# A change to a kernel

A Trainium2 kernel in Tile. Each change is traced through the code before it is run; then its result is given, and at the end why.

## The inputs

From the reference program:

~~~python
D_MODEL = 1024
BATCH = 1
SEQ = 1024
DEPTH = 1
CHUNK = 64
CONV_CH = D_MODEL // 2
CONV_WIDTH = 31
RET_HEADS = 8
RET_DV = (D_MODEL // 2) // RET_HEADS
RET_DK = RET_DV // 2
D_MIX = CONV_CH + RET_HEADS * RET_DV
N_MEM = 256
XATTN_HEADS = 4
XATTN_HEAD_DIM = D_MODEL // XATTN_HEADS
D_FF = 4 * D_MODEL
ROPE_BASE = 10000.0
EPS = 1e-6
IN_SPLITS = (CONV_CH, CONV_CH, RET_HEADS * RET_DK, RET_HEADS * RET_DK, RET_HEADS * RET_DV, RET_HEADS * RET_DV)
D_IN = sum(IN_SPLITS)
GRID_W = 64
CTX_LEN = 256
N_HEADS = 8
N_KV_HEADS = 2
HEAD_DIM = 64
GQA_GROUP = N_HEADS // N_KV_HEADS
ATT_WIDTH = N_HEADS * HEAD_DIM
KV_WIDTH = N_KV_HEADS * HEAD_DIM
CONV_WIDTH_2 = D_MODEL - ATT_WIDTH
CONV_GROUPS = 8
CONV_K = 3
WINDOW = 128
BLOCK = 128
ROPE_THETA = 10000.0
N_EXPERTS = 16
EC_CAPACITY_FACTOR = 2
D_EXPERT = 1024
IN_WIDTH = ATT_WIDTH + 2 * KV_WIDTH + 3 * CONV_WIDTH_2
_drawn_inputs = setup_inputs
def setup_inputs(seed=0):
    out = dict(first_inputs(seed))
    for name, value in second_inputs(seed + 1).items():
        if name != "x":
            out[name + "_2"] = value
    return out
def setup_inputs(seed=0):
    import zlib
    import numpy as np
    out = dict(_drawn_inputs(seed))
    spreads = {}
    factors = {'norm_mix_w': 2.868,
     'conv_b': 3.204,
     'conv_ln_w': 5.297,
     'conv_ln_b': 6.616,
     'ret_gn_w': 6.232,
     'norm_xattn_w': 8.0,
     'norm_mem_w': 8.0,
     'norm_mlp_w': 3.073,
     'ctx_2': 3.867,
     'b_ada_2': 4.615,
     'sink_2': 8.0,
     'g_ffn_2': 3.066}
    for name, (base, spread) in spreads.items():
        noise = np.random.default_rng([zlib.crc32(name.encode()), seed]).standard_normal(out[name].shape)
        drawn = base * np.exp(spread * noise) if base else spread * noise
        out[name] = __import__('jax').numpy.asarray(drawn.astype(out[name].dtype))
    for name, factor in factors.items():
        out[name] = (out[name] * factor).astype(out[name].dtype)
    return out
~~~

## The kernel

This version passes the check below. Parts that the changes do not touch are left out, as marked.

~~~python
import math
from contextlib import ExitStack
import numpy as np
import concourse.bass as bass
import concourse.tile as tile
from concourse import mybir
from concourse._compat import with_exitstack
F32 = mybir.dt.float32
F32R = mybir.dt.float32r
BF = mybir.dt.bfloat16
I32 = mybir.dt.int32
U32 = mybir.dt.uint32
AF = mybir.ActivationFunctionType
OP = mybir.AluOpType
AX = mybir.AxisListType
EPS = 1e-6
MLP_CHUNKS = [2, 2] + [4] * 7
D = 1024
S = 1024
HALF = 512
NEG = -1.0e30
INV_FREQ = [1.0, 0.5623413324356079, 0.3162277638912201, 0.17782793939113617,
            0.10000000149011612, 0.05623413249850273, 0.03162277489900589,
            0.017782794311642647, 0.009999999776482582, 0.005623413249850273,
            0.003162277629598975, 0.0017782794311642647, 0.0010000000474974513,
            0.000562341301701963, 0.0003162277571391314, 0.00017782794020604342]
@with_exitstack
def tile_kernel(ctx: ExitStack, tc: tile.TileContext, d, out, stop=None, dbg=None):
    nc = tc.nc
    pe, act, dve, pool = nc.tensor, nc.scalar, nc.vector, nc.gpsimd
    cst = ctx.enter_context(tc.tile_pool(name="cst", bufs=1))
    sb = ctx.enter_context(tc.tile_pool(name="sb", bufs=1))
    psum = ExitStack()
    ps = [psum.enter_context(tc.tile_pool(name="psA", bufs=1, space=bass.MemoryType.PSUM))]
    def new_psum(name):
        psum.close()
        ps[0] = psum.enter_context(tc.tile_pool(name=name, bufs=1, space=bass.MemoryType.PSUM))
    ctx.callback(psum.close)
    dr = ctx.enter_context(tc.tile_pool(name="dr", bufs=1, space=bass.MemoryType.DRAM))
    cnt = [0]
    def nm(s):
        cnt[0] += 1
        return f"{s}_{cnt[0]}"
    def R(i, shape, dt=F32, name="r"):
        return sb.tile(shape, dt, tag=f"R{i}", bufs=1, name=nm(name))
    def T(i, shape, dt=F32, name="t"):
        return sb.tile(shape, dt, tag=f"T{i}", bufs=1, name=nm(name))
    def B(i, name="b"):
        return ps[0].tile([128, 512], F32, tag=f"B{i}", bufs=1, name=nm(name))
    class Ring:
        def __init__(self, items):
            self.items, self.n = list(items), 0
        def __call__(self):
            self.n += 1
            return self.items[(self.n - 1) % len(self.items)]
    tn = {}
    def tiny(shape, role=None, ring=32):
        n = tn.get(role, 0)
        tn[role] = n + 1
        return sb.tile(shape, F32, tag=f"y{role or ''}{n % ring}", bufs=1, name=nm("y"))
    ident = cst.tile([128, 128], F32, name="ident")
    with tc.high_priority(offset=4500):
        nc.sync.dma_start(ident, d["ident"])
    small = cst.tile([128, 216], F32, name="small")
    with tc.high_priority(offset=4000):
        nc.sync.dma_start(small, d["small"])
    kc = cst.tile([128, 40], F32, name="kc")
    nc.sync.dma_start(kc, d["kconst"])
    convw = small[:, 0:124].rearrange("p (c w) -> p c w", c=4)
    convb = small[:, 124:128]
    convw2 = small[:, 128:140].rearrange("p (c w) -> p c w", c=4)
    cvec = small[:, 140:156]
    g_in, g_x, g_mlp, g_mem, g_mix, g_ffn = (small[:, 156 + 8 * i:164 + 8 * i] for i in range(6))
    g_ret, ln_w, ln_b = (small[:, 204 + 4 * i:208 + 4 * i] for i in range(3))
    zeta = kc[:, 0:8]
    xi = kc[:, 8:16]
    g128 = kc[:, 16:18]
    hmask = kc[:, 18:22]
    invf = kc[:, 22:38]
    def bcast(t, src, n):
        nc.sync.dma_start(t, bass.AP(tensor=src.tensor, offset=src.offset, ap=[[0, 128], [1, n]]))
        return t
    def bc(i, src, n=1024):
        return bcast(R(i, [128, n], name="bc"), src, n)
    def split(hi, lo, src):
        act.activation(hi, src, AF.Copy)
        dve.tensor_sub(lo, src, hi.bitcast(F32))
    raw_ring = [Ring([("raw", i) for i in range(3)])]
    w_ring = [Ring(range(5))]
    def raw_unit(src):
        pre, i = raw_ring[0]()
        raw = sb.tile([128, 1024], F32, tag=f"{pre}{i}", bufs=1, name=nm("raw"))
        nc.sync.dma_start(raw, src)
        return raw
    def wunits(src, i0, n, ahead=1500):
        res = []
        with tc.high_priority(offset=ahead):
            for u in range(i0, i0 + n):
                raw = raw_unit(src[u])
                w = sb.tile([128, 2, 1024], F32R, tag=f"W{w_ring[0]()}", bufs=1, name=nm("w"))
                split(w[:, 0, :], w[:, 1, :], raw)
                res.append(w)
        return res
    def mm3(out_, l, r, first, last):
        pe.matmul(out_, l[0], r[0], start=first, stop=False)
        pe.matmul(out_, l[0], r[1], start=False, stop=False)
        pe.matmul(out_, l[1], r[0], start=False, stop=last)
    def tm_part(p, lhs, units, k0, first, last):
        n = 2 * len(units)
        for k in range(n):
            w = units[k // 2]
            o = (k % 2) * 512
            mm3(p, lhs(k0 + k), (w[:, 0, o:o + 512], w[:, 1, o:o + 512]), first and k == 0, last and k == n - 1)
    def tm_block(p, lhs, units):
        tm_part(p, lhs, units, 0, True, True)
    def fm_block(p, unit, rhs, n=512):
        for k in range(8):
            mm3(p[:, :n], (unit[:, 0, k * 128:(k + 1) * 128], unit[:, 1, k * 128:(k + 1) * 128]),
                rhs(k), k == 0, k == 7)
    def rsqrt_of(ss, scale, n=1, eps=EPS):
        v = tiny([128, n])
        dve.tensor_scalar(v, ss, scale, eps, op0=OP.mult, op1=OP.add)
        s = tiny([128, n])
        act.activation(s, v, AF.Sqrt)
        r = tiny([128, n])
        dve.reciprocal(r, s)
        a = tiny([128, n])
        dve.tensor_mul(a, r, r)
        dve.tensor_mul(a, a, v)
        dve.tensor_scalar(a, a, -0.5, 1.5, op0=OP.mult, op1=OP.add)
        r2 = tiny([128, n])
        dve.tensor_mul(r2, r, a)
        return r2
    junk = cst.tile([128, 1024], BF, name="junk")
    def sumsq(x):
        ss = tiny([128, 1])
        act.activation(junk, x, AF.Square, accum_out=ss)
        return ss
    def row_rstd(x):
        return rsqrt_of(sumsq(x), 1.0 / D)
    def unit_rows(x):
        dve.tensor_scalar(x, x, row_rstd(x), None, op0=OP.mult)
        return x
    def scaled(dst, x, r, gain):
        dve.scalar_tensor_tensor(dst, x, r, gain, op0=OP.mult, op1=OP.mult)
        return dst
    tmod = Ring([4, 5, 7])
    def evac_split(hi, lo, p, gain=None, shift=None):
        if gain is None:
            act.activation(hi, p, AF.Copy)
            dve.tensor_sub(lo, p, hi.bitcast(F32))
        elif shift is None:
            act.activation(hi, p, AF.Copy, scale=gain)
            dve.scalar_tensor_tensor(lo, p, gain, hi.bitcast(F32), op0=OP.mult, op1=OP.subtract)
        else:
            n = p.shape[-1]
# ... lines 157 to 160 left out
    def col(c, k):
        return None if c is None else c[:, k:k + 1]
    def to_fm(xs, regs, banks, name="hT", gain=None, shift=None):
        res = []
        for k, reg in enumerate(regs):
            p = B(banks(), "ptT")
            for j, x in enumerate(xs):
                pe.transpose(p[:, j * 128:(j + 1) * 128], x[:, k * 128:(k + 1) * 128], ident)
            h = R(reg, [128, 2, 512], F32R, name=name)
            evac_split(h[:, 0, :], h[:, 1, :], p, col(gain, k), col(shift, k))
            res.append(h)
        return res
    def fm_pairs(xs, regs, banks, gain, shift=None):
        res = []
        for kp in range(4):
            p = B(banks(), "ptP")
            for kk in range(2):
                for j, x in enumerate(xs):
                    o = kk * 256 + j * 128
                    k = 2 * kp + kk
# ... lines 181 to 187 left out
        return res
    def pair_rhs(hP, sl):
        def f(k):
            h = hP[k // 2]
            return (h[:, k % 2, 0, sl], h[:, k % 2, 1, sl])
        return f
    def fm_one(x, regs, banks, parts=(0, 1), res=None, gain=None, shift=None):
        res = {} if res is None else res
        for kp in parts:
            p = B(banks(), "pt1")
            for kk in range(4):
                k = 4 * kp + kk
                pe.transpose(p[:, kk * 128:(kk + 1) * 128], x[:, k * 128:(k + 1) * 128], ident)
            h = R(regs[kp], [128, 2, 512], F32R, name="x1T")
            if gain is None:
                evac_split(h[:, 0, :], h[:, 1, :], p)
            else:
                f = T(tmod(), [128, 512], name="mod")
                for kk in range(4):
                    k, cs_ = 4 * kp + kk, rows(kk)
                    act.activation(f[:, cs_], p[:, cs_], AF.Identity, scale=col(gain, k), bias=col(shift, k))
                dve.tensor_copy(h[:, 0, :], f)
                dve.tensor_sub(h[:, 1, :], f, h[:, 0, :].bitcast(F32))
            res[kp] = h
        def f(k):
            h = res[k // 4]
            o = (k % 4) * 128
            return (h[:, 0, o:o + 128], h[:, 1, o:o + 128])
        return f, res
    def tile_of(hT, t):
        half, j = divmod(t, 4)
        def f(k):
            h = hT[half][k]
            return (h[:, 0, j * 128:(j + 1) * 128], h[:, 1, j * 128:(j + 1) * 128])
        return f
    def half_of(hT, half):
        def f(k):
            h = hT[half][k]
            return (h[:, 0, :], h[:, 1, :])
        return f
    def rows(t, n=1):
        return slice(t * 128, (t + n) * 128)
    def dbg_store(name, ap, src):
        if dbg is not None and name in dbg:
            nc.gpsimd.dma_start(dbg[name][ap], src)
    def load(t, src):
        nc.sync.dma_start(t, src)
        return t
    def store(dst, t):
        nc.sync.dma_start(dst, t)
    def dram(shape, name, dt=F32):
        return dr.tile(shape, dt, name=name)
    H = {0: list(range(0, 8)), 1: list(range(8, 16))}
# ... lines 241 to 244 left out
    for half in range(2):
        with tc.high_priority(offset=4000 if half == 0 else 0):
            xs = [load(R([17, 18, 19, 20, 24, 25, 26, 27][half * 4 + j], [128, 1024], name="x"), x_d[rows(half * 4 + j), :])
                  for j in range(4)]
            hT[half] = to_fm([unit_rows(x) for x in xs], H[half], pt, gain=g_in)
    xs = [unit_rows(load(R(28 + j, [128, 1024], name="mem"), d["mem"][rows(j), :])) for j in range(2)]
    memT = fm_pairs(xs, [16, 22, 23, 32], pt, g_mem)
    pos_i = cst.tile([128, 8], I32, name="pos_i")
    load(pos_i, d["positions"])
    posf = cst.tile([128, 8], F32, name="posf")
# ... lines 255 to 259 left out
    TWO_PI = 2 * math.pi
# ... lines 261 to 263 left out
    MAGIC = 12582912.0
    def turns(k, a, unit):
        dve.tensor_scalar(k, a, 1.0 / (TWO_PI * unit), MAGIC, op0=OP.mult, op1=OP.add)
        dve.tensor_scalar(k, k, MAGIC, unit, op0=OP.subtract, op1=OP.mult)
    def less(a, k, c):
        dve.scalar_tensor_tensor(a, k, -c, a, op0=OP.mult, op1=OP.add)
    turns(k1, ang, 1024.0)
    less(ang, k1, C1)
# ... lines 272 to 276 left out
    less(ang, k2, C3)
    dve.tensor_scalar(a2_, ang, math.pi / 2, None, op0=OP.add)
    turns(k2, a2_, 1.0)
    less(a2_, k2, C1)
# ... lines 281 to 290 left out
    for c in range(4):
        ua, ub = wunits(d["w_in_fm"], 2 * c, 2)
        for half in range(2):
            sl = slice(half * HALF, (half + 1) * HALF)
            p = B(pm(), "cb")
            fm_block(p, ub, half_of(hT, half))
# ... lines 297 to 301 left out
            dve.tensor_mul(uh, p, sg)
            store(u_d[c][:, sl], uh)
    with tc.high_priority(offset=-3000):
        for c in range(4):
            uc = load(R(17 + c % 2, [128, 1024], name="u"), u_d[c])
            yc = R(19 + c % 2, [128, 1024], name="y")
            dve.tensor_scalar(yc, uc, convw[:, c, 30:31], convb[:, c:c + 1], op0=OP.mult, op1=OP.add)
            for s in range(1, 31):
                dve.scalar_tensor_tensor(yc[:, s:], uc[:, :1024 - s], convw[:, c, 30 - s:31 - s], yc[:, s:],
                                         op0=OP.mult, op1=OP.add)
            store(y_d[c], yc)
    qr_d = [dram([128, 2, 512], f"qr_{t}") for t in range(8)]
    v_d = [dram([128, 512], f"v_{t}") for t in range(8)]
    yr_d = [dram([128, 512], f"yr_{t}") for t in range(8)]
    uni = wunits(d["w_in_tm"], 4, 4)
    for t in range(8):
# ... lines 318 to 322 left out
        A = T(4 + 2 * (t % 2), [128, 512], name="rotA")
# ... lines 324 to 328 left out
        A = A.rearrange("p (g h f) -> p g h f", g=16, h=2)
# ... lines 330 to 336 left out
    def v_tile(t):
        p = B(pv_ring(), "v")
        tm_block(p, tile_of(hT, t), uv)
        r2 = T(tr2(), [128, 512], name="vt")
        act.activation(r2, p, AF.Copy)
        store(v_d[t], r2)
    M = load(R(21, [128, 8, 128], name="M"), d["decay"].rearrange("p (h i) -> p h i", h=8))
# ... lines 344 to 347 left out
    def retention(t):
# ... lines 349 to 358 left out
        qkT = qkTs[0][:, t % 2, :]
        act.activation(qkT, p, AF.Copy)
        for hh in range(4):
            hs = slice(32 * hh, 32 * hh + 32)
            act.activation(qbd[hs, :, hh, :], p[hs, 0:256].rearrange("p (b i) -> p b i", b=2), AF.Copy)
        PT = []
        for b in range(2):
# ... lines 366 to 371 left out
        for b in range(2):
# ... lines 373 to 377 left out
            for r in range(2):
                act.activation(yF[64 * r:64 * r + 64, 2 * b:2 * b + 2, :], pv[64 * r:64 * r + 64, :, r, :], AF.Copy)
        p = B(2, "yT")
        for q in range(4):
# ... lines 382 to 394 left out
        if t < 7:
# ... lines 396 to 403 left out
            p4 = p.rearrange("p (b h e) -> p b h e", b=2, h=4)
            for hh in range(4):
                hs = slice(32 * hh, 32 * hh + 32)
                act.activation(kvm[hs, :, hh, :], p4[hs, :, hh, :], AF.Copy)
            if t == 0:
                dve.tensor_copy(St, kvm.rearrange("p b h e -> p (b h e)"))
            else:
                for b in range(2):
                    vs = slice(b * 256, (b + 1) * 256)
                    dve.scalar_tensor_tensor(St[:, vs], St[:, vs], g128[:, b:b + 1], kvm[:, b].rearrange("p h e -> p (h e)"),
                                             op0=OP.mult, op1=OP.add)
        st = tiny([128, 8, 6], "bst", 1)
        mv = tiny([128, 8, 2], "bmv", 2)
# ... lines 417 to 421 left out
        for h in range(8):
            dve.tensor_scalar(yt[:, h, :], yt[:, h, :], mv[:, h, 0:1], r[:, h:h + 1], op0=OP.subtract, op1=OP.mult)
        ytf = yt.rearrange("p h e -> p (h e)")
        dve.tensor_mul(ytf, rg, ytf)
# ... lines 426 to 429 left out
    def rg_tile(t):
        p = B(pv_ring(), "rg")
        tm_block(p, tile_of(hT, t), ug)
        r2 = T(tr2(), [128, 512], name="rg")
        act.activation(r2, p, AF.Silu)
        store(qr_d[t][:, 1, :], r2)
# ... lines 436 to 442 left out
    H = {0: [0, 1, 2, 3, 8, 9, 10, 11], 1: [4, 5, 6, 7, 12, 13, 14, 15]}
    ptl = Ring([6, 7])
    zr = Ring([0, 1, 2, 3])
    def merged_ret(half):
        yr = [R(17 + 2 * half + i, [128, 2, 512], name="yr") for i in range(2)]
        for j in range(4):
            load(yr[j // 2][:, j % 2, :], yr_d[half * 4 + j])
        return to_fm([yr[j // 2][:, j % 2, :] for j in range(4)], H[half][:4], ptl, name="mT", gain=g_ret)
    def merged_conv(half):
# ... lines 452 to 456 left out
        for j in range(4):
            p = B(ptl(), "yc")
            for c in range(4):
                pe.transpose(p[:, c * 128:(c + 1) * 128], yh[c // 2][:, c % 2, rows(j)], ident)
# ... lines 461 to 465 left out
            z = R(zr(), [128, 512], name="z")
            dve.tensor_scalar(z, p, mv[:, 0:1], r, op0=OP.subtract, op1=OP.mult)
            zs.append(z)
        con = []
# ... lines 470 to 502 left out
    def add_out(src, units_src, act_T, tiles, dst_d, name, hxr):
        for nb in range(2):
            uni = wunits(units_src, 4 * nb, 4)
            cs = slice(nb * 512, (nb + 1) * 512)
            for t in tiles:
                x = load(hxr(), src[rows(t), cs])
                p = B(pm(), "wo")
                tm_block(p, tile_of(act_T, t), uni)
                dve.tensor_add(x, p, x)
                store(dst_d[rows(t), cs], x)
                dbg_store(name, (rows(t), cs), x)
    def hx_place():
        return T(hxT(), [128, 512], name="hx")
    def normed(src, half, g, regs, hregs, name):
        xs = []
        for j in range(4):
            x = load(R(regs[j], [128, 1024], name="hin"), src[rows(half * 4 + j), :])
            xs.append(unit_rows(x))
        return to_fm(xs, hregs, pt, name=name, gain=g)
    h1_d = dram([1024, 1024], "h1_d")
    h2_d = dram([1024, 1024], "h2_d")
    HIN = [17, 18, 19, 20]
# ... lines 525 to 529 left out
    def xattn(half):
        oT = []
        for h in range(4):
# ... lines 533 to 541 left out
            for jp in range(2):
# ... lines 543 to 552 left out
                nmx = tiny([128, 2])
                dve.tensor_scalar(nmx, mx, -1.0 / 16, None, op0=OP.mult)
                P = T(Pring(), [128, 2, 256], name="P")
                sm = tiny([128, 2])
# ... lines 557 to 561 left out
                for jj in range(2):
                    dve.tensor_scalar(P[:, jj, :], P[:, jj, :], rs[:, jj:jj + 1], None, op0=OP.mult)
                    Ps.append(P[:, jj, :])
            PT = []
# ... lines 566 to 593 left out
    ones = cst.tile([128, 1], F32, name="ones")
    dve.memset(ones, 1.0)
    cs = cst.tile([128, 16], F32, name="cs")
    act.activation(cs, cvec, AF.Silu)
    def mod_group(g):
        r0, sl = g // 2, slice((g % 2) * 512, (g % 2) * 512 + 512)
        srcs = [(0, r0)] + ([(8, 6 + r0)] if r0 < 2 else [])
        accs = [T(4 + i, [128, 512], name="macc") for i in range(len(srcs))]
        for c in range(4):
            raw = load(R(32, [128, 1024], name="wada"), d["w_ada"][g * 4 + c]).rearrange("p (j n) -> p j n", j=2)
            for j in range(2):
                k = 2 * c + j
                for (o, _), a in zip(srcs, accs):
                    if k == 0:
                        dve.tensor_scalar(a, raw[:, j, :], cs[:, o:o + 1], None, op0=OP.mult)
                    else:
                        dve.scalar_tensor_tensor(a, raw[:, j, :], cs[:, o + k:o + k + 1], a, op0=OP.mult, op1=OP.add)
        ba = T(6, [1, 512], name="ba")
        load(ba, bass.AP(tensor=d["b_ada"].tensor, offset=d["b_ada"].offset + g * 512, ap=[[512, 1], [1, 512]]))
        for (_, r), a in zip(srcs, accs):
            p = B(pt(), "mod")
            pe.matmul(p[:1, :], ones, a, start=True, stop=True)
            row = T(7, [1, 512], name="mrow")
            dve.tensor_add(row, p[:1, :], ba)
            store(mod_d[r:r + 1, sl], row)
    rr = Ring([0, 1])
    rv = Ring([2, 3])
    UT = {0: [16, 21, 22, 23], 1: [17, 18, 19, 20]}
    ch0 = 0
    for ch, fbs in enumerate(MLP_CHUNKS):
# ... lines 624 to 643 left out
        for nb, t in order:
            if nb not in uni:
                uni[nb] = wunits(d["down_tm"], ch0 + nb * nu, nu)
            sl = slice(nb * 512, (nb + 1) * 512)
            p = B(pm(), "dn")
            tm_block(p, tile_of(uT, t), uni[nb])
            dve.tensor_add(acc[t][:, sl], p, acc[t][:, sl])
        ch0 += fbs
        if 1 <= ch < 7:
            mod_group(2 * ch - 2)
            mod_group(2 * ch - 1)
    def row_bc(i, r):
        return bc(i, mod_d[r:r + 1, :])
    def gain_of(i, src, r, tmp):
        a = row_bc(i, r)
        g = bc(tmp, src)
        dve.scalar_tensor_tensor(a, a, 1.0, g, op0=OP.add, op1=OP.mult)
        return a
    wf = bc(32, d["norm_f_w"])
    modc = cst.tile([128, 4, 8], F32, name="modc")
    for i, r in enumerate((1, 0, 7, 6)):
        load(modc[:, i, :], mod_d[r:r + 1, :].rearrange("o (k p) -> p (o k)", k=8))
    for i in (0, 2):
        dve.scalar_tensor_tensor(modc[:, i, :], modc[:, i, :], 1.0, g_mix, op0=OP.add, op1=OP.mult)
    a1, sh1, ca1, csh = (modc[:, i, :] for i in range(4))
    x2_d = dram([1024, 1024], "x2_d")
    hT2 = {}
    Z = [4, 5, 6, 7, 16, 17, 18, 19]
    zs = []
    for t in range(8):
# ... lines 674 to 685 left out
        z = R(Z[t], [128, 1024], name="z")
        dve.tensor_scalar(z, x, r3, None, op0=OP.mult)
        act.activation(x, x, AF.Copy, scale=r)
        store(x2_d[rows(t), :], x)
        zs.append(z)
# ... lines 691 to 693 left out
    def rotate(dst, p, nh, t):
        pv = p.rearrange("p (g f) -> p g f", f=32)
        A = T(2, [128, nh * 64], name="rA")
# ... lines 697 to 701 left out
        A = A.rearrange("p (h x f) -> p h x f", h=nh, x=2)
# ... lines 703 to 707 left out
    def kv_tile(lhs, uni, t, kdst, vdst):
# ... lines 709 to 718 left out
        else:
            act.activation(kr, p[:, 0:128], AF.Copy)
        kd = wk.rearrange("p (h l i e) -> p h l i e", h=2, l=2, i=2)
        kr3 = kr.rearrange("p (h e) -> p h e", h=2)
        for i in range(2):
            act.activation(kd[:, :, 0, i, :], kr3, AF.Copy)
            dve.tensor_sub(kd[:, :, 1, i, :], kr3, kd[:, :, 0, 0, :].bitcast(F32))
        pp = B(pt(), "kT")
        for i in range(4):
            pe.transpose(pp[:, rows(i)], wk[:, rows(i)].bitcast(F32), ident)
        for i in range(4):
            act.activation(kdst[i], pp[:, rows(i)], AF.Copy)
        v2 = vdst.rearrange("p (h l e) -> p h l e", h=2, l=2)
        pv = p[:, 128:256].rearrange("p (h e) -> p h e", h=2)
# ... lines 733 to 737 left out
    def kv_latent(t, uni):
        kv_tile(tile_of(hT2, t), uni, t, [K2[i][:, rows(t)] for i in range(4)], V2[1 + t // 4][:, t % 4, :])
    def q_tile(t, uni):
        p = B(pm(), "q2")
        tm_block(p, tile_of(hT2, t), uni)
        qr = T(t % 2, [128, 512], name="qr")
        rotate(qr, p, 8, t)
        store(q_d[t], qr)
# ... lines 746 to 748 left out
    for t in range(2):
        hcT = fm_one(cx[t], [14, 15], pt, gain=ca1, shift=csh)[0]
        kv_tile(hcT, ukv, None, [K2c[:, i, rows(t)] for i in range(4)], V2[0][:, t, :])
    hT2[1] = to_fm(zs[4:], H[1], pt, name="hT2", gain=a1, shift=sh1)
# ... lines 753 to 758 left out
    sink8 = cst.tile([128, 8], F32, name="sink8")
    bcast(sink8, d["sink"], 8)
    nsink = cst.tile([128, 8], F32, name="nsink")
    dve.tensor_scalar(nsink, sink8, -1.0, None, op0=OP.mult)
    wmr = T(7, [128, 512], F32R, name="wmr")
    wm = load(T(8, [128, 512], name="wm"), d["wmask"])
    act.activation(wmr, wm, AF.Copy)
    identr = wmr[:, 384:512]
    at_d = [dram([512, 512], f"at_{h}") for h in range(2)]
    new_psum("psB")
    PO = Ring([5])
    PTB = Ring([6, 7])
    pT = Ring([(0, 1), (2, 3)])
    w_ring[0] = Ring(range(4))
    PW = sb.tile([128, 3, 640], F32, tag="W4", bufs=1, name="PW")
    def p_place(kv, i):
        if kv == 0:
            return R(28 + i, [128, 640], name="P2")
        return R(18, [128, 640], name="P2") if i == 3 else PW[:, i, :]
    def attention(t):
        qt = load(T(6, [128, 512], name="qt"), q_d[t])
        qT = R([19, 32][t % 2], [128, 4, 2, 128], F32R, name="qT2")
        p = B(PTB(), "q2T")
        for i in range(4):
            pe.transpose(p[:, rows(i)], qt[:, rows(i)], ident)
        p4 = p.rearrange("p (h i) -> p h i", h=4)
        for r in range(2):
            src = p4[64 * r:64 * r + 64, :, :]
            act.activation(qT[0:64, :, r, :], src, AF.Copy)
            dve.tensor_sub(qT[64:128, :, r, :], src, qT[0:64, :, r, :].bitcast(F32))
        qT = qT.rearrange("p h r i -> p (h r) i")
        lo, hi = max(t - 1, 0), min(t + 1, 7)
        nl = (hi - lo + 1) * 128
        m0 = 0 if t > 0 else 128
        for kv in range(2):
            Pl = []
            for hp in range(2):
                sm = tiny([128, 4, 2])
                nmx = tiny([128, 2])
                h0 = 4 * kv + 2 * hp
                for jj in range(2):
                    h = h0 + jj
                    s2 = ps[0].tile([128, 1024], F32, tag=f"D{jj}", bufs=1, name=nm("s2"))
                    pc, pl, sc = s2[:, 256:512], s2[:, 512:512 + nl], s2[:, 256:512 + nl]
                    pe.matmul(pl, identr, wmr[:, m0:m0 + nl], start=True, stop=False)
                    for l in range(2):
                        pe.matmul(pl, qT[:, h, :], K2[2 * kv + l][:, lo * 128:lo * 128 + nl],
                                  start=False, stop=(l == 1))
                    for l in range(2):
                        pe.matmul(pc, qT[:, h, :], K2c[:, 2 * kv + l, :], start=(l == 0), stop=(l == 1))
                    mx = tiny([128, 1])
                    dve.tensor_reduce(mx, sc, axis=AX.X, op=OP.max)
                    dve.scalar_tensor_tensor(nmx[:, jj:jj + 1], mx, -0.125, nsink[:, h:h + 1], op0=OP.mult, op1=OP.min)
                    P = p_place(kv, 2 * hp + jj)
                    act.activation(P[:, :256 + nl], sc, AF.Exp, bias=nmx[:, jj:jj + 1], scale=0.125,
                                   accum_out=sm[:, 0, jj:jj + 1])
                    Pl.append(P)
                dve.tensor_add(sm[:, 2, :], sink8[:, h0:h0 + 2], nmx)
                act.activation(sm[:, 1, :], sm[:, 2, :], AF.Exp)
                rs = tiny([128, 2])
                dve.tensor_add(rs, sm[:, 0, :], sm[:, 1, :])
                dve.reciprocal(rs, rs)
                for jj in range(2):
                    P = Pl[2 * hp + jj]
                    dve.tensor_scalar(P[:, :256 + nl], P[:, :256 + nl], rs[:, jj:jj + 1], None, op0=OP.mult)
            nkb = 2 + (hi - lo + 1)
            po = B(PO(), "o2")
            for kb in range(nkb):
                p = B(PTB(), "P2T")
                for i in range(4):
                    pe.transpose(p[:, rows(i)], Pl[i][:, rows(kb)], ident)
                i0, i1 = pT()
                ph, pl_ = T(i0, [128, 512], F32R, name="P2h"), T(i1, [128, 512], F32R, name="P2l")
                evac_split(ph, pl_, p)
                vt = kb if kb < 2 else 4 + lo + kb - 2
                vv = V2[vt // 4][:, vt % 4, kv * 128:(kv + 1) * 128]
                last = kb == nkb - 1
                if last:
                    pe.matmul(po[:64, :], vv[:, :64], pl_, start=False, stop=False)
                pe.matmul(po, vv, ph, start=(kb == 0), stop=last)
                if not last:
                    pe.matmul(po[:64, :], vv[:, :64], pl_, start=False, stop=False)
            cor = T(4, [128, 512], name="cor")
            act.activation(cor[64:128, :], po[64:128, :], AF.Copy)
            att = T(5, [128, 512], name="att")
            dve.tensor_add(att[0:64, :], po[0:64, :], cor[64:128, :])
            ao = at_d[t // 4][kv * 256:(kv + 1) * 256, rows(t % 4)].rearrange("(h e) i -> e h i", h=4)
            store(ao, att[0:64, :].rearrange("p (h i) -> p h i", h=4))
    for t in range(8):
        attention(t)
    c_d = {}
    pmc = Ring([0])
    for c in range(4):
        uni = wunits(d["w_in2_fm"], 3 * c, 3)
        uc = R(16, [128, 1024], name="u2")
        yc = R(17, [128, 1024], name="y2")
        for half in range(2):
            sl = slice(half * HALF, (half + 1) * HALF)
            g = T(8, [128, 512], name="cg")
            p = B(pmc(), "cg")
            fm_block(p, uni[0], half_of(hT2, half))
            act.activation(g, p, AF.Copy)
            p = B(pmc(), "hv")
            fm_block(p, uni[1], half_of(hT2, half))
            dve.tensor_mul(uc[:, sl], p, g)
        dve.tensor_scalar(yc, uc, convw2[:, c, 1:2], None, op0=OP.mult)
        dve.scalar_tensor_tensor(yc[:, 1:], uc[:, :1023], convw2[:, c, 0:1], yc[:, 1:], op0=OP.mult, op1=OP.add)
        dve.scalar_tensor_tensor(yc[:, :1023], uc[:, 1:], convw2[:, c, 2:3], yc[:, :1023], op0=OP.mult, op1=OP.add)
        c_d[c] = dram([128, 1024], f"c_{c}")
        for half in range(2):
            sl = slice(half * HALF, (half + 1) * HALF)
            p = B(pmc(), "bg")
            fm_block(p, uni[2], half_of(hT2, half))
            dve.tensor_mul(yc[:, sl], p, yc[:, sl])
            store(c_d[c][:, sl], yc[:, sl])
    w_ring[0] = Ring(range(5))
    new_psum("psC")
    gt1 = row_bc(16, 2)
    a2 = gain_of(17, d["g_ffn"], 4, 32)
    sh2 = row_bc(32, 3)
    x3_d = dram([1024, 1024], "x3_d")
    hf_d = dram([1024, 1024], "hf_d")
    wr = T(8, [128, 8, 16], name="wr")
    aff = T(7, [128, 4, 48], name="aff")
    dve.memset(aff, 0.0)
    load(wr, d["w_router"].rearrange("p (k e) -> p k e", k=8))
    modc2 = cst.tile([128, 2, 8], F32, name="modc2")
    for i, r in enumerate((4, 3)):
        load(modc2[:, i, :], mod_d[r:r + 1, :].rearrange("o (k p) -> p (o k)", k=8))
    dve.scalar_tensor_tensor(modc2[:, 0, :], modc2[:, 0, :], 1.0, g_ffn, op0=OP.add, op1=OP.mult)
    p = B(7, "lb")
    for k in range(8):
        pe.matmul(p[:, :16], modc2[:, 1, k:k + 1].to_broadcast([128, 128]), wr[:, k, :], start=(k == 0), stop=(k == 7))
    lbias = cst.tile([128, 16], F32, name="lbias")
    act.activation(lbias, p[:, :16], AF.Copy)
    dve.tensor_mul(wr, wr, modc2[:, 0, :, None].to_broadcast([128, 8, 16]))
    pw = Ring([0, 1, 2, 3])
    pr_ = Ring([4, 5, 6])
    mfr = Ring([18, 19, 20, 21])
    gtr = Ring([0, 1, 2, 3])
    fTr = Ring([22, 23])
    def mixed(half):
        m2 = []
        for kp in range(4):
            f = R(mfr(), [128, 2, 512], name="mf")
            for i in range(2):
                k = 2 * kp + i
                load(f[:, i, :], at_d[half][rows(k), :] if k < 4 else c_d[k - 4][:, half * 512:(half + 1) * 512])
            for i in range(2):
                m = R(H[half][2 * kp + i], [128, 2, 512], F32R, name="m2")
                split(m[:, 0, :], m[:, 1, :], f[:, i, :])
                m2.append(m)
        m2 = {half: m2}
        hx = [load(R(24 + 4 * half + j, [128, 1024], name="x2"), x2_d[rows(half * 4 + j), :]) for j in range(4)]
        af = aff[:, :, 32 * half:32 * half + 16]
        for nb in range(2):
            uni = wunits(d["w_out2_tm"], 4 * nb, 4)
            for j in range(4):
                t = half * 4 + j
                x = hx[j]
                p = B(pw(), "wo2")
                tm_block(p, tile_of(m2, t), uni)
                sl = slice(nb * 512, (nb + 1) * 512)
                g = T(gtr(), [128, 512], name="gated")
                dve.tensor_mul(g, p, gt1[:, sl])
                dve.tensor_add(x[:, sl], g, x[:, sl])
                if nb == 0:
                    continue
                fT = R(fTr(), [128, 8, 128], name="x3T")
                for b in range(2):
                    p = B(pr_(), "x3T")
                    for i in range(4):
                        pe.transpose(p[:, rows(i)], x[:, rows(4 * b + i)], ident)
                    act.activation(fT[:, 4 * b:4 * b + 4, :].rearrange("p k i -> p (k i)"), p, AF.Copy)
                pl = B(pr_(), "lg")
                for k in range(8):
                    pe.matmul(pl[:, :16], fT[:, k, :], wr[:, k, :], start=(k == 0), stop=(k == 7))
                r = row_rstd(x)
                dve.scalar_tensor_tensor(af[:, j, :], pl[:, :16], r, lbias, op0=OP.mult, op1=OP.add)
                store(x3_d[rows(t), :], x)
                dbg_store("x3", (rows(t), slice(0, 1024)), x)
                scaled(x, x, r, a2)
                dve.tensor_add(x, x, sh2)
                store(hf_d[rows(t), :], x)
        mx = tiny([128, 4])
        dve.tensor_reduce(mx, af, axis=AX.X, op=OP.max)
        dve.tensor_sub(af, af, mx[:, :, None].to_broadcast([128, 4, 16]))
        act.activation(af, af, AF.Exp)
        sm = tiny([128, 4])
        dve.tensor_reduce(sm, af, axis=AX.X, op=OP.add)
        dve.reciprocal(sm, sm)
        dve.tensor_mul(af, af, sm[:, :, None].to_broadcast([128, 4, 16]))
    mixed(0)
    mixed(1)
    anti = T(6, [128, 128], name="anti")
    load(anti, d["anti"])
    aT = T(4, [48, 512], name="aT")
    p = B(7, "aT")
    for j in range(4):
        pe.transpose(p[:48, rows(j)], aff[:, j, :], ident)
    act.activation(aT, p[:48, :], AF.Copy)
    top = T(5, [48, 3, 128], name="top")
    G, Iu, If = top[:, 0, :], top[:, 1, :].bitcast(U32), top[:, 2, :]
    for r in range(16):
        sl = slice(8 * r, 8 * r + 8)
        dve.max(G[:, sl], aT)
        dve.max_index(Iu[:, sl], G[:, sl], aT)
        if r < 15:
            dve.match_replace(out=aT, in_to_replace=G[:, sl], in_values=aT, imm_value=-1.0)
    dve.tensor_scalar(If, Iu, kc[:48, 38:39], None, op0=OP.add)
    p = B(4, "GT")
    pe.transpose(p[:, 0:48], G, ident[:48, :48])
    pe.transpose(p[:, 48:96], If, ident[:48, :48])
    gi = T(0, [128, 2, 3, 16], name="gi")
    dve.tensor_copy(gi.rearrange("p a h e -> p (a h e)"), p[:, :96])
    A = gi[:, :, 0, :]
    p = B(5, "rev")
    pe.matmul(p[:, :96], anti, gi.rearrange("p a h e -> p (a h e)"), start=True, stop=True)
    bd = T(1, [128, 2, 3, 16], name="bd")
    dve.tensor_copy(bd.rearrange("p a h e -> p (a h e)"), p[:, :96])
    bv = bd[:, :, 2, :]
    GT = cst.tile([128, 16], F32, name="GT")
    IT = cst.tile([128, 16], U32, name="IT")
    pick = T(2, [128, 2, 16], name="pick")
    dve.tensor_sub(pick[:, 1, :], A[:, 1, :], bv[:, 1, :])
    dve.tensor_tensor(pick[:, 0, :], A[:, 0, :], bv[:, 0, :], op=OP.is_ge)
    dve.tensor_mul(pick[:, 1, :], pick[:, 1, :], pick[:, 0, :])
    dve.tensor_add(IT, pick[:, 1, :], bv[:, 1, :])
    dve.tensor_max(GT, A[:, 0, :], bv[:, 0, :])
    it_last = cst.tile([128, 1], F32, name="it_last")
    dve.tensor_add(it_last, pick[:, 1, 15:16], bv[:, 1, 15:16])
    raw_ring[0] = Ring([("R", i) for i in list(range(8, 16)) + list(range(0, 8))] + [("raw", i) for i in range(3)])
    PTB = Ring([6, 7])
    gt2 = row_bc(30, 5)
    pga = Ring([0, 1, 2, 3])
    sar = Ring([0, 1])
    xT = {}
    def gather(e):
        xs = R(16 + e % 2, [128, 1024], name="xs")
        nc.gpsimd.indirect_dma_start(out=xs, out_offset=None, in_=hf_d,
                                     in_offset=bass.IndirectOffsetOnAxis(ap=IT[:, e:e + 1], axis=0))
        b = 18 + 2 * (e % 2)
        xT[e] = fm_one(xs, [b, b + 1], PTB)[0]
    gather(0)
    for e in range(16):
        hh = R(22 + e % 2, [128, 1024], name="hh")
        hreg = [24 + 2 * (e % 2), 25 + 2 * (e % 2)]
        hT_, hres = None, {}
        for nb in range(2):
            sl = slice(nb * 512, (nb + 1) * 512)
            ua = wunits(d["experts"], e * 24 + nb * 8, 4, 1500 if e + nb else 1)
            p = B(pga(), "ga")
            tm_block(p, xT[e], ua)
            sa = T(sar(), [128, 512], name="sa")
            act.activation(sa, p, AF.Silu)
            uu = wunits(d["experts"], e * 24 + nb * 8 + 4, 4)
            p = B(pga(), "up")
            tm_block(p, xT[e], uu)
            dve.tensor_mul(hh[:, sl], p, sa)
            hT_, hres = fm_one(hh, hreg, PTB, parts=(nb,), res=hres)
        if e < 15:
            gather(e + 1)
        yy = R(28 + e % 2, [128, 1024], name="yy")
        pd = [B(4 + nb, "dn") for nb in range(2)]
        for kp in range(2):
            for nb in range(2):
                ud = wunits(d["experts"], e * 24 + 16 + kp * 4 + nb * 2, 2)
                tm_part(pd[nb], hT_, ud, 4 * kp, kp == 0, kp == 1)
        for nb in range(2):
            sl = slice(nb * 512, (nb + 1) * 512)
            dve.scalar_tensor_tensor(yy[:, sl], pd[nb], GT[:, e:e + 1], gt2[:, sl], op0=OP.mult, op1=OP.mult)
        if e < 15:
            nc.gpsimd.indirect_dma_start(out=x3_d, out_offset=bass.IndirectOffsetOnAxis(ap=IT[:, e:e + 1], axis=0),
                                         in_=yy, in_offset=None, compute_op=OP.add)
    gf = bc(16, d["g_final"])
    iota = bc(18, d["iota"])
    hot = R(31, [128, 1024], F32R, name="hot")
    dve.tensor_scalar(hot, iota, it_last, None, op0=OP.is_equal)
    yr = sb.tile([128, 2, 1024], F32R, tag=f"W{w_ring[0]()}", bufs=1, name=nm("yr"))
    for nb in range(2):
        sl = slice(nb * 512, (nb + 1) * 512)
        split(yr[:, 0, sl], yr[:, 1, sl], yy[:, sl])
    pf_ = Ring([6, 7, 0, 1, 2, 3])
    xs = [raw_unit(x3_d[rows(t), :]) for t in range(8)]
    for t in range(8):
        x = xs[t]
        for nb in range(2):
            sl = slice(nb * 512, (nb + 1) * 512)
            p = B(pf_(), "fin")
            for l in range(2):
                pe.matmul(p, hot[:, rows(t)], yr[:, l, sl], start=(l == 0), stop=(l == 1))
            dve.tensor_add(x[:, sl], p, x[:, sl])
        scaled(x, x, row_rstd(x), gf)
        store(out[rows(t), :], x)
def _tm(W, cols):
    K = W.shape[0]
    res = []
    for c0 in cols:
        b = W[:, c0:c0 + 512].reshape(K // 256, 2, 128, 512)
        res.append(np.transpose(b, (0, 2, 1, 3)).reshape(K // 256, 128, 1024))
    return np.ascontiguousarray(np.concatenate(res, 0))
def _fm(W, cols):
    res = []
    for c0 in cols:
        b = W[:, c0:c0 + 128].reshape(-1, 8, 128, 128)
        res.append(np.transpose(b, (0, 2, 1, 3)).reshape(-1, 128, 1024))
    return np.ascontiguousarray(np.concatenate(res, 0))
def _colp(v):
    return np.ascontiguousarray(v.reshape(-1, 128).T)
def _constants():
    h = np.arange(8, dtype=np.float64)
    lg = np.log1p(-np.exp2(-5.0 - h))
    p = np.arange(128)
    kc = np.zeros((128, 40), np.float32)
    sc = 32.0 ** -0.5
    kc[:, 0:8] = np.exp(lg[None, :] * (127 - p)[:, None])
    kc[:, 8:16] = np.exp(lg[None, :] * (p + 1)[:, None]) * sc
    for b in range(2):
        kc[:, 16 + b] = np.exp(lg[4 * b + p // 32] * 128)
    for hh in range(4):
        kc[:, 18 + hh] = (p // 32 == hh)
    kc[:, 38] = 512.0 * (p >= 32)
    kc[:, 22:38] = np.array(INV_FREQ, np.float32)[None, :]
    j = p[:, None]
    i = p[None, :]
    same = (j // 64) == (i // 64)
    M = np.zeros((128, 8, 128), np.float64)
    for hh in range(8):
        M[:, hh, :] = np.where(same, np.exp(lg[hh] * np.abs(i - j)), np.where(j < i, np.exp(lg[hh] * np.maximum(i - j, 0)), 0.0)) * sc
    row = np.repeat(np.arange(16), 64).astype(np.float32)
    col = np.tile(np.arange(64), 16).astype(np.float32)
    inv = np.array(INV_FREQ, np.float32)
    ang = np.concatenate([row[:, None] * inv, col[:, None] * inv], -1).astype(np.float64)
    rope = np.stack([np.cos(ang), np.sin(ang)], 0).reshape(2, 8, 128, 32)
    rope = np.ascontiguousarray(np.transpose(rope, (2, 0, 1, 3)).reshape(128, 512).astype(np.float32))
    wm = np.zeros((128, 512), np.float32)
    wm[:, 0:128] = np.where(j < i, NEG, 0.0).T
    wm[:, 256:384] = np.where(j > i, NEG, 0.0).T
    wm[:, 384:512] = np.eye(128)
    return {"ident": np.eye(128, dtype=np.float32), "iota": np.arange(1024, dtype=np.float32), "anti": np.ascontiguousarray(np.eye(128, dtype=np.float32)[::-1]), "kconst": kc, "rope": rope, "wmask": wm,
            "decay": M.reshape(128, 1024).astype(np.float32)}
def layout(inputs):
    f = {k: np.asarray(v) for k, v in inputs.items()}
    a = dict(_constants())
    a["x"] = f["x"][0]
    a["positions"] = np.ascontiguousarray(f["positions"].reshape(8, 128).T)
    small = np.zeros((128, 216), np.float32)
    small[:, 0:124] = np.transpose(f["conv_w"].reshape(31, 4, 128), (2, 1, 0)).reshape(128, 124)
    small[:, 124:128] = _colp(f["conv_b"])
    small[:, 128:140] = np.transpose(f["conv_w_2"].reshape(3, 4, 128), (2, 1, 0)).reshape(128, 12)
    small[:, 140:148] = _colp(f["c_2"][0])
# ... lines 1110 to 1118 left out
    a["g_ffn"] = f["g_ffn_2"][0]
    a["g_final"] = f["g_final_2"]
    a["sink"] = f["sink_2"][0]
    a["mem"] = f["mem"][0]
    a["ctx"] = f["ctx_2"][0]
    a["b_ada"] = f["b_ada_2"][0]
    W = f["w_in"]
# ... lines 1126 to 1141 left out
    W = f["w_in_2"][0]
# ... lines 1143 to 1157 left out
def build(shapes, stop=None, dbg=None):
    import concourse.bacc as bacc
    nc = bacc.Bacc("TRN2", target_bir_lowering=False, num_devices=1)
    d = {n: nc.dram_tensor(n, s, dt, kind="ExternalInput").ap() for n, (s, dt) in shapes.items()}
    out = nc.dram_tensor("out_0_dram", (S, D), F32, kind="ExternalOutput").ap()
    dd = {n: nc.dram_tensor(n, s, F32, kind="ExternalOutput").ap() for n, s in (dbg or {}).items()}
    with tile.TileContext(nc) as tc:
        tile_kernel(tc, d, out, stop=stop, dbg=dd)
    return nc
def kernel(**inputs):
    from concourse.bass_utils import run_bass_kernel_spmd as _run
    arrays = layout(inputs)
    nc = build({n: (v.shape, mybir.dt.from_np(v.dtype)) for n, v in arrays.items()})
    r = _run(nc, [arrays], core_ids=[0])
    return r.results[0]["out_0_dram"].reshape(1, S, D)
~~~

## The check

Each version is built for the chip and then run in the instruction-level simulator with its race detector on. The run must end, and the outputs must be finite and agree with the reference within bounds. A version can fail by a data race, a semaphore race, a deadlock, NaN or inf, wrong values, a read of memory that it has not written, or a refusal by the build. The simulator fills memory that was never written with NaN and refuses most reads of bytes that still belong to an earlier tile. Tile gives a tile its slot at its first write; tiles of one tag take their slots in the order in which the code first writes them, while other ready work may be reordered; a deadlock over slots is found when the kernel is built. The race detector takes semaphore waits and drains, with what follows from them, as order. Queue order serves between TensorE's matmuls and transposes, except in the row-tile case below; on another engine it does not order a compute instruction's write after an earlier compute instruction's read, whatever the distance. It also counts as data races, when nothing orders them, two engines on one PSUM bank and 32-partition quadrant, reads included; two matmuls from different row tiles of one tiling mode into one bank and quadrant; and two Pool instructions in which different Q7 cores both read or both write the same 16 partitions, the cores being counted from each operand's start partition. A wait on an engine's compute instruction covers its earlier compute instructions. Most reads of SBUF or PSUM bytes last written under another tensor's name are refused, padding included.

## Change 1, to the kernel above

~~~diff
--- before.py
+++ after.py
@@ -857,19 +857,23 @@
             g = T(8, [128, 512], name="cg")
             p = B(pmc(), "cg")
             fm_block(p, uni[0], half_of(hT2, half))
-            act.activation(g, p, AF.Copy)
+            with tc.high_priority(offset=2000):
+                act.activation(g, p, AF.Copy)
             p = B(pmc(), "hv")
             fm_block(p, uni[1], half_of(hT2, half))
-            dve.tensor_mul(uc[:, sl], p, g)
-        dve.tensor_scalar(yc, uc, convw2[:, c, 1:2], None, op0=OP.mult)
-        dve.scalar_tensor_tensor(yc[:, 1:], uc[:, :1023], convw2[:, c, 0:1], yc[:, 1:], op0=OP.mult, op1=OP.add)
-        dve.scalar_tensor_tensor(yc[:, :1023], uc[:, 1:], convw2[:, c, 2:3], yc[:, :1023], op0=OP.mult, op1=OP.add)
+            with tc.high_priority(offset=2000):
+                dve.tensor_mul(uc[:, sl], p, g)
+        with tc.high_priority(offset=2000):
+            dve.tensor_scalar(yc, uc, convw2[:, c, 1:2], None, op0=OP.mult)
+            dve.scalar_tensor_tensor(yc[:, 1:], uc[:, :1023], convw2[:, c, 0:1], yc[:, 1:], op0=OP.mult, op1=OP.add)
+            dve.scalar_tensor_tensor(yc[:, :1023], uc[:, 1:], convw2[:, c, 2:3], yc[:, :1023], op0=OP.mult, op1=OP.add)
         c_d[c] = dram([128, 1024], f"c_{c}")
         for half in range(2):
             sl = slice(half * HALF, (half + 1) * HALF)
             p = B(pmc(), "bg")
             fm_block(p, uni[2], half_of(hT2, half))
-            dve.tensor_mul(yc[:, sl], p, yc[:, sl])
+            with tc.high_priority(offset=2000):
+                dve.tensor_mul(yc[:, sl], p, yc[:, sl])
             store(c_d[c][:, sl], yc[:, sl])
     w_ring[0] = Ring(range(5))
     new_psum("psC")
@@ -987,22 +991,22 @@
     dve.tensor_max(GT, A[:, 0, :], bv[:, 0, :])
     it_last = cst.tile([128, 1], F32, name="it_last")
     dve.tensor_add(it_last, pick[:, 1, 15:16], bv[:, 1, 15:16])
-    raw_ring[0] = Ring([("R", i) for i in list(range(8, 16)) + list(range(0, 8))] + [("raw", i) for i in range(3)])
+    raw_ring[0] = Ring([("R", i) for i in H[0] + [24, 25, 26, 27, 18, 19, 20, 21]]
+                       + [("raw", i) for i in range(3)] + [("R", i) for i in H[1] + [32]])
     PTB = Ring([6, 7])
-    gt2 = row_bc(30, 5)
+    gt2 = row_bc(16, 5)
     pga = Ring([0, 1, 2, 3])
     sar = Ring([0, 1])
     xT = {}
     def gather(e):
-        xs = R(16 + e % 2, [128, 1024], name="xs")
+        xs = R(28, [128, 1024], name="xs")
         nc.gpsimd.indirect_dma_start(out=xs, out_offset=None, in_=hf_d,
                                      in_offset=bass.IndirectOffsetOnAxis(ap=IT[:, e:e + 1], axis=0))
-        b = 18 + 2 * (e % 2)
-        xT[e] = fm_one(xs, [b, b + 1], PTB)[0]
+        xT[e] = fm_one(xs, [29, 30], PTB)[0]
     gather(0)
     for e in range(16):
-        hh = R(22 + e % 2, [128, 1024], name="hh")
-        hreg = [24 + 2 * (e % 2), 25 + 2 * (e % 2)]
+        hh = R(31, [128, 1024], name="hh")
+        hreg = [22, 23]
         hT_, hres = None, {}
         for nb in range(2):
             sl = slice(nb * 512, (nb + 1) * 512)
@@ -1018,7 +1022,7 @@
             hT_, hres = fm_one(hh, hreg, PTB, parts=(nb,), res=hres)
         if e < 15:
             gather(e + 1)
-        yy = R(28 + e % 2, [128, 1024], name="yy")
+        yy = R(17, [128, 1024], name="yy")
         pd = [B(4 + nb, "dn") for nb in range(2)]
         for kp in range(2):
             for nb in range(2):
@@ -1030,8 +1034,8 @@
         if e < 15:
             nc.gpsimd.indirect_dma_start(out=x3_d, out_offset=bass.IndirectOffsetOnAxis(ap=IT[:, e:e + 1], axis=0),
                                          in_=yy, in_offset=None, compute_op=OP.add)
-    gf = bc(16, d["g_final"])
-    iota = bc(18, d["iota"])
+    gf = bc(28, d["g_final"])
+    iota = bc(29, d["iota"])
     hot = R(31, [128, 1024], F32R, name="hot")
     dve.tensor_scalar(hot, iota, it_last, None, op0=OP.is_equal)
     yr = sb.tile([128, 2, 1024], F32R, tag=f"W{w_ring[0]()}", bufs=1, name=nm("yr"))
~~~

### Trace

1. Hunks in order.
 - Conv loop (c = 0..3): the `act.activation(g, p, AF.Copy)`, the two `dve.tensor_mul` and the three tap instructions on `yc` move inside `tc.high_priority(offset=2000)`. Tags T8, R16, R17, bank B0. Operands and shapes stay.
 - `raw_ring[0]`: from 19 places to `H[0]` + 24–27 + 18–21 + raw0–2 + `H[1]` + 32.
 - `gt2` goes from R30 to R16.
 - `gather`: `xs` goes to R28 always, and x1T to R29/R30 always.
 - `hh` goes to R31 and `hreg` to 22, 23, without alternation.
 - `yy` goes to R17 always.
 - Tail: `gf` goes to R28 and `iota` to R29; `hot` stays R31.

2. Conv hunk. Can priority move a write before a needed read? For half 0, `g` in T8 is written from bank B0 and "hv" is the next B0 tile, whose first matmul needs B0 released by the copy. `uc[:, sl]` then reads B0 and `g`. For half 1, "cg" takes B0 after that multiply, and T8 is rewritten only after the same multiply has read `g`. The taps need both halves of `uc`. `tensor_mul(yc[:, sl], p, yc[:, sl])` follows the taps by its data dependency, and the store follows it. Priority only picks among ready work; the tracked dependencies still produce the waits. For c = 3, `yc` in R17 waits for the store of c = 2. In-place operands match start for start as before, so no new overlap arises.

3. Could the raised priority lock slots? R16, R17, T8 and B0 are one slot each and their first writes keep code order. In every case the old tile's last reader stands earlier in the code than the new tile's first write: `uc` is last read in the taps of c and rewritten at c + 1. Later, `gt1` takes R16 and `a2` takes R17, after the conv loop. Taking the earliest unscheduled instruction in code order, nothing later in the code holds its slot.

4. Ring contents. `H` was last printed as `{0: [0, 1, 2, 3, 8, 9, 10, 11], 1: [4, 5, 6, 7, 12, 13, 14, 15]}`; a left-out line might reassign it, but `Z` beginning with R4–R7 while `to_fm` fills `H[0]` fits this form. Count: 8 + 8 + 3 + 8 + 1 = 28 places.
 The ring's R tags are 0–15, 18–21, 24–27 and 32. The fixed expert tags are 16 (`gt2`), 17 (`yy`), 22 and 23 (`hres`), 28 (`xs`), 29 and 30 (`xT`), 31 (`hh`). The two sets do not meet.

5. First trip, e = 0. `ua` takes R0–3 and `uu` R8–11; nb = 1 takes R24–27 and R18–21; the eight down units take raw0–2, R4–7 and R12. Who last held these? R0–3 and R8–11: `m2` of `mixed(0)`. R24–27: `x` of `mixed(0)`, last read by the `hf_d` store. R18–21: `mf`, last read by `split` in `mixed(1)`. R4–7 and R12: `m2` of `mixed(1)`, last read by `tm_block`. All of these readers precede the expert loop in code, so a load with `ahead=1500` simply waits for its slot.

6. Fixed tags at e = 0. `gt2` in R16 follows `gt1`, last read in `mixed(1)`. R28–31 held the `x2` tiles of `mixed(1)`, last read by their stores to `hf_d`; `gather(0)` reads `hf_d` and needs those stores anyway. R22/23 were `fT`, read by transposed-logit matmuls before. R17 was `a2`, last read in `scaled`. R32 was `sh2`, last read in `mixed(1)`, and enters the ring only at index 27.

7. Does losing the alternation close a cycle? The order at trip e is: gate/up matmuls on R29/R30, `hh` to R31, `fm_one` to R22 then R23, `gather(e + 1)`, then `yy` and the down matmuls.
 - `gather(e + 1)` writes R28: the transposes of `xs` e lie earlier.
 - It writes R29/R30: the readers of `xT[e]` are the gate and up `tm_block`s, all earlier in trip e. The down matmuls read `hT_` (R22/23) instead.
 - `hh` e + 1 in R31: `hh` e is last read by the transposes of `fm_one(..., parts=(1,))`, earlier.
 - R22 at e + 1: the last reader is `tm_part` of trip e, earlier in code.
 - `yy` e + 1 in R17: the reader is the accumulate DMA of e, earlier.
 Middle trip e = 7 and last gather, issued at e = 14, behave alike. Overlap shrinks; no reader of an old tile stands after the first write of its successor.

8. PSUM: `PTB` alternates 6/7, `pga` 0–3, `pd` 4/5. Those calls are unchanged, so the bank sequence in code is the same.

9. DRAM order. The accumulating scatters into `x3_d` and the gathers from `hf_d` keep their text and tensors. The Trainium skill's DMA page warns that an accumulate must not run beside another access of the same bytes; the x3 stores and successive scatters share tile `x3_d`, whose tracked writes give waits between them. The new rotation of `yy` only adds a wait: `dve.scalar_tensor_tensor` into R17 must await the previous scatter's reading.

10. Tail. Expert units: 16 × 24 = 384, and 384 − 13 × 28 = 20. The final eight `raw_unit(x3_d...)` take ring indices 20–27: R5, R6, R7, R12, R13, R14, R15, R32. Eight distinct places let all eight be loaded before the first is consumed, and none is repeated. Are any of these live? Their last contents are raw expert units already split.

11. `gf` in R28: `xs` 15 was transposed in trip 14's gather. `iota` in R29: the reader of `xT[15]` ended in trip 15's gate/up. `hot` in R31: `hh` 15 was transposed before the downs. `yy` of e = 15 stays in R17, which nothing rewrites before `split(yr[:, 0, sl], yr[:, 1, sl], yy[:, sl])`. `gt2` in R16 is last read in the `dve.scalar_tensor_tensor` into `yy` of e = 15, before the tail.

12. Unwritten bytes and size. `raw`, `xs`, `gt2`, `gf` and `iota` are filled whole by DMA; R22, R23, R29 and R30 tiles are filled whole by `evac_split` as before (its gain-less branch is printed). Every moved tile is 4 KiB per partition, and each tag here already carries a 4 KiB tile: R32 through `sh2`, R28–31 through `x2`, R22/23 through `fT`. No growth in space.

13. Weighing. The fault looked for hardest was a slot cycle from single tags. The riskiest new access is `gather(e + 1)` overwriting R29/R30 within trip e; it is closed because the last `tm_block(p, xT[e], uu)` stands before `gather(e + 1)`. The tail's eight simultaneous loads are closed by the residue 20 in a ring of 28. Remaining doubt rests with left-out lines and schedule details. The forecast is that the version passes.

Verdict before the run: it passes the check (chance of passing: 91 in 100).

### Result

The version passed the check.

## Why change 1 passed

A near version deadlocked:

~~~text
DeadlockException: Deadlock detected!
Tile raw_3031_16493 (needed by I-16494, InstDMACopy from kernel.py::96) is waiting for a slot of tag 'R18' of pool 'sb' (bufs=1); all of that tag's slots are held by raw_2956_16130.
Tile raw_3035_16515 (needed by I-16516, InstDMACopy from kernel.py::96) is waiting for a slot of tag 'R20' of pool 'sb' (bufs=1); all of that tag's slots are held by raw_2960_16152.
Tile raw_3037_16520 (needed by I-16521, InstDMACopy from kernel.py::96) is waiting for a slot of tag 'R21' of pool 'sb' (bufs=1); all of that tag's slots are held by raw_2962_16157.
[cut]
~~~

From that version to this one:

~~~diff
--- before.py
+++ after.py
@@ -51,8 +51,5 @@
         def __init__(self, items):
             self.items, self.n = list(items), 0
-            self.first = []
         def __call__(self):
-            if self.first:
-                return self.first.pop(0)
             self.n += 1
             return self.items[(self.n - 1) % len(self.items)]
@@ -995,8 +992,6 @@
     it_last = cst.tile([128, 1], F32, name="it_last")
     dve.tensor_add(it_last, pick[:, 1, 15:16], bv[:, 1, 15:16])
-    places = [("R", i) for i in H[0] + [24, 25, 26, 27, 18, 19, 20, 21]] + [("raw", i) for i in range(3)] + [("R", i) for i in H[1] + [32]]
-    raw_ring[0] = Ring(places)
-    raw_ring[0].first = places[:5] + [("R", i) for i in (22, 23, 17, 31)]
-    raw_ring[0].n = 5
+    raw_ring[0] = Ring([("R", i) for i in H[0] + [24, 25, 26, 27, 18, 19, 20, 21]]
+                       + [("raw", i) for i in range(3)] + [("R", i) for i in H[1] + [32]])
     PTB = Ring([6, 7])
     gt2 = row_bc(16, 5)
~~~

The place most easily broken is the read-ahead of expert weights: `raw_unit` takes tags from `raw_ring[0]`, and each raw tile must wait for the earlier tile of its tag. The new list holds R0–15, R18–21, R24–27, R32 and raw0–2. The expert loop's own tiles use R16, R17, R22, R23 and R28–31, so no raw tile waits on `hh`, `hres`, `xs` or `yy`.

The near version lent R22, R23, R17 and R31 once, after five draws. Unit 8 then took R31, and unit 8 belongs to the nb = 1 `ua`, drawn after the nb = 0 `dve.tensor_mul(hh[:, sl], p, sa)` had already put `hh` in R31. Unit 8 waits for `hh` to be released; `hh` is released only after its nb = 1 half is computed and transposed, which needs unit 8. In this version draw 8 is R24.

The message names R18, R20 and R21, not R31, and is cut. The name gap 3031 − 2956 = 75 fits 28 units of two names plus 19 others, likely from expert 0's first down unit to expert 1's fifth. Those stuck raws likely stand behind unit 8. The rule is in the code and the check: one slot per tag, first writes in code order.

The trace in hindsight. The forecast was right. Step 4 decided it, by setting the ring's R tags against the fixed expert tags and finding no common one; step 7 closed the single-slot tags. Recounted: the ring has 28 places, 384 − 13 × 28 = 20, and indices 20–27 are R5, R6, R7, R12, R13, R14, R15 and R32. Step 4 rests on `H` not being reassigned in a left-out line, and says so. The pass settles the doubts about schedule and left-out lines for the simulator only; a run on a chip is not run.

To carry over. When a prefetch ring borrows tags that the loop's own tiles use, place each draw in code order against that tile's first write and last read, and check that the last read does not need the drawn data.
